# Hybrid SSD and sliding-attention transformer block with grouped top-2 mixture of experts

A Trainium2 kernel in Tile, and a series of changes to it. Each change is traced through the code, then its result is given.

The kernel normalises and projects the tokens in two halves of 512, runs a chunked state-space scan and windowed attention, and projects both back into the residual. `route` then picks a group and two experts per token, and `records_ahead` and `records` use one-hot sums to build per-group token lists. `experts` walks 32 expert pairs: each pair gathers its tokens, runs gate and up products through `pair_in`, the down product through `pair_out`, and adds its rows to group accumulators in `combine`. Tile gives slots by tag and orders readers and writers, while `self.pe`, which calls `keep_in_program_order`, pins chosen instructions in program order. `weave` interleaves companion generators such as `first_slots()` and `records(g)` with the matmuls of `pair_in`, and a final loop serves tokens that exceeded the slot limits.

## The inputs

The reference program's inputs, by name, type and shape:

~~~text
x: float32 [1, 1024, 1024]
norm_mix: float32 [1, 1024]
w_in: float32 [1, 1024, 3856]
conv_w: float32 [1, 4, 1536]
conv_b: float32 [1, 1536]
dt_bias: float32 [1, 16]
a_log: float32 [1, 16]
d_skip: float32 [1, 16]
ssd_norm: float32 [1, 1024]
attn_sinks: float32 [1, 16]
attn_norm: float32 [1, 1024]
w_out: float32 [1, 2048, 1024]
norm_ffn: float32 [1, 1024]
w_router_group: float32 [1, 1024, 8]
w_router_expert: float32 [1, 1024, 64]
w_gate: float32 [1, 64, 1024, 512]
w_up: float32 [1, 64, 1024, 512]
w_down: float32 [1, 64, 512, 1024]
norm_final: float32 [1024]
~~~

## The kernel

This version passes the check below. Parts that the changes do not touch are left out, as marked.

~~~python
from contextlib import ExitStack
import concourse.bass as bass
import concourse.tile as tile
from concourse import mybir
from concourse.bass import ds
from concourse.masks import make_identity
F32 = mybir.dt.float32
F32R = mybir.dt.float32r
BF16 = mybir.dt.bfloat16
I32 = mybir.dt.int32
AF = mybir.ActivationFunctionType
OP = mybir.AluOpType
AX = mybir.AxisListType
PSUM = bass.MemoryType.PSUM
DRAM = bass.MemoryType.DRAM
EPS = 1e-6
D = 1024
SEQ = 1024
HALF = 512
NCH = 4
HEADS = 16
PAIRS = 8
GROUPS = 8
EPG = 8
NEXP = 64
FF = 512
SLOTS = 64
GCAP = 192
ROWS = (128, GCAP - 128)
REC = 19
NOV = 24
NEG = -1.0e30
FAR = 8192.0
C_GMIX, C_GFFN, C_DSK, C_GSSD, C_GATT = 0, 8, 16, 24, 32
C_CW, C_CB, C_ALOG, C_SINK, C_DTB = 40, 88, 100, 116, 132
C_ALL = 133
SLOT = ({"x": (9, 10), "xn": (0, 1, 2, 3), "att": (4, 5, 6, 7), "ssd": (8, 9, 10, 0), "o": (1, 2), "hq": 3},
        {"x": (8, 9), "xn": (4, 5, 6, 7), "att": (3, 1, 2, 0), "ssd": (8, 9, 10, 4), "o": (5, 6), "hq": 7})
ORDER = [(2 * n + e, i) for n in range(NEXP // 2) for i in range(6) for e in range(2)]
ROOM = (None,) * 9 + (8, 9, 3, 1, 2, 0, 10, 4, 5, 6, 7) + (None,) * 1
class Block:
    def __init__(self, ctx, tc, a, out):
        self.ctx, self.tc, self.nc, self.a, self.out = ctx, tc, tc.nc, a, out
    def constants(self):
        nc, tc = self.nc, self.tc
        per, fp = self.per, self.fp
        dram = self.ctx.enter_context(tc.tile_pool(name="dram", bufs=1, space=DRAM))
        self.prm = per.tile([128, C_ALL], F32, name="prm")
        nc.scalar.dma_start(self.prm, self.a["prm"])
        self.ones = self.wp.tile([128, 128], F32, name="ones")
        nc.vector.memset(self.ones, 1.0)
        self.ident = per.tile([128, 128], F32, name="ident")
        make_identity(nc, self.ident)
        self.incl = fp.tile([128, 128], F32, name="incl")
        nc.gpsimd.affine_select(out=self.incl, in_=self.ones, pattern=[[1, 128]], base=0,
                                channel_multiplier=-1, compare_op=OP.is_ge, fill=0.0)
        self.nsink = fp.tile([128, 16], F32, name="nsink")
        nc.vector.tensor_scalar(self.nsink, self.prm[:, C_SINK:C_SINK + 16], -1.0, None, op0=OP.mult)
        self.before = per.tile([128, 128], BF16, name="before")
        nc.gpsimd.affine_select(out=self.before, in_=self.ones, pattern=[[1, 128]], base=-1,
                                channel_multiplier=-1, compare_op=OP.is_ge, fill=0.0)
        self.ones_b = per.tile([128, 128], BF16, name="ones_b")
        nc.vector.memset(self.ones_b, 1.0)
        self.cur = fp.tile([128, 128], I32, name="cur")
        low = fp.tile([128, 128], F32, name="low", tag="sq", bufs=2)
# ... lines 66 to 68 left out
        self.fold = fp.tile([128, HEADS], F32, name="fold")
# ... lines 70 to 72 left out
        self.iota = per.tile([128, 128], F32, name="iota")
        nc.gpsimd.iota(self.iota, pattern=[[1, 128]], base=0, channel_multiplier=0,
                       allow_small_or_imprecise_dtypes=True)
        self.down8 = per.tile([128, 8], F32, name="down8")
        nc.vector.tensor_scalar(self.down8, self.iota[:, 0:8], -1.0, 8.0, op0=OP.mult, op1=OP.add)
        table = fp.tile([1, 1], F32, name="table")
        self.tc.keep_in_program_order(nc.scalar.activation(table, self.ones[0:1, 0:1], AF.Sqrt))
        self.cw = fp.tile([128, 60], F32, name="cw")
        nc.vector.tensor_scalar(self.cw, self.prm[:, C_CW:C_CW + 60], 0.5, None, op0=OP.mult)
        self.member = [self.wp.tile([128, NCH, 72], BF16, name=f"member{i}") for i in range(2)]
        self.rec = per.tile([128, 8, REC], F32, name="rec")
# ... lines 84 to 86 left out
        self.void = per.tile([128, 2, REC], F32, name="void")
# ... lines 88 to 91 left out
        self.eps = per.tile([128, 1], F32, name="eps")
        nc.vector.memset(self.eps, EPS)
        self.place = per.tile([128, 8], F32, name="place")
        self.first = per.tile([128, 8, 2], F32, name="first")
        self.over = per.tile([128, 8, 8], F32, name="over")
        self.ovt = per.tile([1, NOV + 1], I32, name="ovt")
        self.ov_stores = []
        self.hbuf = dram.tile([SEQ, D], F32, name="hbuf")
        self.recs_ov = dram.tile([NOV * SLOTS, REC], F32, name="recs_ov")
        self.acs_d = [dram.tile([64, 128], F32, name=f"acs_d{i}") for i in range(2)]
    def constants_late(self):
        nc = self.nc
        self.wr = self.wp.tile([128, 8, 72], F32, name="wr")
# ... lines 105 to 109 left out
        blank = self.fp.tile([128, n, REC], F32, name="blank", tag="sq", bufs=2)
        nc.gpsimd.memset(blank, 0.0)
        nc.gpsimd.dma_start(self.recs_ov.rearrange("(p n) r -> p n r", p=128), blank)
    def col(self, base, i):
        return self.prm[:, base + i:base + i + 1]
    def rsqrt(self, out, ss, n):
        nc = self.nc
        nc.vector.tensor_scalar(out, ss, 1.0 / n, EPS, op0=OP.mult, op1=OP.add)
        nc.scalar.activation(out, out, AF.Sqrt)
        nc.vector.reciprocal(out, out)
    def half_unit(self, src):
        nc = self.nc
        raw = self.wp.tile([128, 4, 128], F32, name="raw", bufs=3)
        hi = self.wp.tile([128, 4, 128], F32R, name="whi", bufs=3)
        lo = self.wp.tile([128, 4, 128], F32R, name="wlo", bufs=3)
        nc.sync.dma_start(raw, src)
        nc.scalar.activation(hi, raw, AF.Copy)
        nc.gpsimd.tensor_tensor(lo, raw, hi.bitcast(F32), op=OP.subtract)
        return hi, lo
    def pe(self, mm):
        return self.tc.keep_in_program_order(mm)
    def pieces_ahead(self, sources, n=2):
        ready = []
        for src in sources:
            ready.append(self.half_unit(src))
            if len(ready) > n:
                yield ready.pop(0)
        yield from ready
# ... lines 138 to 149 left out
    def mm(self, ps, w, acts, first, last):
        h, l = w
        nk = len(acts)
        for k in range(nk):
            self.nc.tensor.matmul(ps, h[:, k, :], acts[k][:, 0, :], start=first and k == 0, stop=False)
            self.nc.tensor.matmul(ps, h[:, k, :], acts[k][:, 1, :], start=False, stop=False)
        for k in range(nk):
            self.nc.tensor.matmul(ps, l[:, k, :], acts[k][:, 0, :], start=False,
                                  stop=last and k == nk - 1)
    def slot(self, n):
        return self.act.tile([128, 2, 2, HALF], F32R, name="slot", tag=f"s{n}", bufs=1)
    def split_scaled(self, t, u, gain):
        nc = self.nc
        nc.scalar.activation(t[:, 0, :], u, AF.Copy, scale=gain)
        nc.vector.scalar_tensor_tensor(t[:, 1, :], u, gain, t[:, 0, :].bitcast(F32),
                                       op0=OP.mult, op1=OP.subtract)
    def rooms_in(self, hf):
        x = self.x = []
        for n in SLOT[hf]["x"]:
            t = self.slot(n).bitcast(F32)
            x += [t[:, 0, 0], t[:, 0, 1], t[:, 1, 0], t[:, 1, 1]]
        self.squares = self.fp.tile([128, HALF], F32, name="xsq", tag="gsq", bufs=1)
    def tokens_in(self, hf, k):
        self.nc.sync.dma_start(self.x[k], self.a["xT"][k * 128:(k + 1) * 128, hf * HALF:hf * HALF + HALF])
    def norm_rooms(self, hf):
        self.xn = []
        for j in range(4):
            t = self.slot(SLOT[hf]["xn"][j])
            self.xn += [t[:, 0], t[:, 1]]
    def norm_scale(self, k):
        self.nc.vector.scalar_tensor_tensor(self.x[k], self.x[k], self.col(C_GMIX, k), self.row,
                                            op0=OP.mult, op1=OP.mult)
    def norm_split(self, k, eng):
        t = self.xn[k]
        self.nc.scalar.activation(t[:, 0, :], self.x[k], AF.Copy)
        eng.tensor_tensor(t[:, 1, :], self.x[k], t[:, 0, :].bitcast(F32), op=OP.subtract)
    def norm_row(self):
        out = {}
        steps = self.scale_steps(self.squares, D, "row0", out, 0)
        next(steps)
        yield
        next(steps)
        self.row = out[0]
        yield
# ... lines 194 to 216 left out
    def projections(self, units, x, out):
        ready = self.pieces_ahead([self.a["w_in"][u, j] for u in units for j in range(2)])
        for u in units:
            ps = self.ps_a.tile([128, HALF], F32, name="acc")
# ... lines 221 to 226 left out
    def proj_first(self, u):
        ps = self.ps_a.tile([128, HALF], F32, name="acc")
        todo = [(i, k, 0) for k in range(8) for i in range(2)] + [(0, k, 1) for k in range(8)]
        for n, (i, k, lo) in enumerate(todo):
            self.pe(self.nc.tensor.matmul(ps, self.raw_w[k // 4][i][:, k % 4, :], self.xg[k][:, lo, :],
                                          start=n == 0, stop=n == len(todo) - 1))
        return ps
    def keep_warm(self, pool, n):
        ps = pool.tile([128, 128], F32, name="warm", tag="t" if pool is not self.ps_m else "m")
        for _ in range(n):
            self.tc.keep_in_program_order(
                self.nc.tensor.matmul(ps, self.ident, self.ident, start=True, stop=True))
    def conv(self, ps, ct, dst, hf):
# ... lines 240 to 256 left out
        th = self.fp.tile([128, HALF], F32, name="th", tag="th", bufs=1)
        nc.scalar.activation(th, acc, AF.Tanh)
        nc.vector.scalar_tensor_tensor(dst, th, 1.0, acc, op0=OP.add, op1=OP.mult)
    def prepare_ssd(self, hf):
        nc = self.nc
        fp = self.fp
        ps = self.ps_a.tile([128, HALF], F32, name="acc")
        wdt = self.wp.tile([128, 4, 128], F32, name="raw", bufs=3).rearrange("p a (b m) -> p (a b) m", m=32)[:, :8]
# ... lines 265 to 271 left out
        dtT = fp.tile([128, HALF], F32, name="dtT", tag="th", bufs=1)
# ... lines 273 to 276 left out
        pt = self.ps_m.tile([128, 64], F32, name="m")
# ... lines 278 to 280 left out
        if hf == 0:
            self.nega = fp.tile([128, HEADS], F32, name="nega")
# ... lines 283 to 285 left out
        s = [fp.tile([128, 64], F32, name=f"sm{i}", bufs=1) for i in range(5)]
# ... lines 287 to 300 left out
        self.dt = fp.tile([128, NCH, HEADS], F32, name="dt", bufs=1)
# ... lines 302 to 306 left out
        pc = self.ps_m.tile([128, 64], F32, name="m")
        self.pe(nc.tensor.matmul(pc, self.incl, z, start=True, stop=True))
        self.acs = fp.tile([128, NCH, HEADS], F32, name="acs", bufs=1)
        acs = self.acs.rearrange("p c h -> p (c h)")
        nc.vector.tensor_copy(acs, pc)
        byhead = fp.tile([128, HEADS, NCH], F32, name="byhead", bufs=1)
        nc.vector.tensor_copy(byhead, pc.rearrange("p (c h) -> p h c", h=HEADS))
        pe = self.ps_m.tile([128, 64], F32, name="m")
        self.pe(nc.tensor.matmul(pe, self.ones, z, start=True, stop=True))
        self.cdec = fp.tile([128, NCH, HEADS], F32, name="cdec", bufs=1)
        nc.scalar.activation(self.cdec.rearrange("p c h -> p (c h)"), pe, AF.Exp)
        self.dte = fp.tile([128, NCH, HEADS], F32, name="dte", bufs=1)
# ... lines 319 to 322 left out
        pr = self.ps_m.tile([64, 128], F32, name="m")
        self.pe(nc.tensor.transpose(pr, byhead.rearrange("p h c -> p (h c)"), self.ident))
        rows = fp.tile([64, 128], F32, name="rows", bufs=1)
        nc.vector.tensor_copy(rows, pr)
        nc.scalar.dma_start(self.acs_d[hf], rows)
    def prepare_bc(self):
        nc, fp = self.nc, self.fp
        self.cb = fp.tile([128, 2, NCH, 128], F32, name="cb", bufs=1)
        self.Bt = fp.tile([128, 2, NCH, 128], F32, name="Bt", bufs=1)
        for g in range(2):
            pb = self.ps_m.tile([128, NCH, 128], F32, name="m")
# ... lines 334 to 338 left out
            pt = self.ps_m.tile([128, NCH, 128], F32, name="m")
# ... lines 340 to 343 left out
    def ssd_rows(self, hf, i):
# ... lines 345 to 348 left out
        for h in range(2):
            t = fp.tile([128, NCH, 128], F32, name="seg", bufs=3)
# ... lines 351 to 354 left out
        erow = fp.tile([128, NCH, 128], F32, name="erow", tag="erow", bufs=1)
# ... lines 356 to 369 left out
    def ssd_pair(self, i, xs, zs):
        nc, fp = self.nc, self.fp
        g = i // 4
        px = self.ps_m.tile([128, NCH, 128], F32, name="m")
        for c in range(NCH):
            self.pe(nc.tensor.transpose(px[:, c, :], xs[:, c * 128:(c + 1) * 128], self.ident))
        xdt = fp.tile([128, NCH, 2, 64], F32, name="xdt", bufs=1)
# ... lines 377 to 379 left out
        xde = fp.tile([128, NCH, 2, 64], F32, name="xde", bufs=1)
        nc.vector.tensor_tensor(xde, xdt, self.dte[:, :, hs, None].to_broadcast([128, NCH, 2, 64]),
                                op=OP.mult)
        prev = fp.tile([128, NCH, 2, 64], F32, name="prev", bufs=1)
        nc.gpsimd.tensor_copy(prev[:, 0], self.state[:, i, :].rearrange("p (h e) -> p h e", h=2))
        yield
        pst = self.ps_m.tile([128, NCH, 128], F32, name="m")
# ... lines 387 to 396 left out
        po = self.ps_m.tile([128, NCH, 128], F32, name="m")
# ... lines 398 to 400 left out
        pd = self.ps_m.tile([128, NCH, 128], F32, name="m")
# ... lines 402 to 405 left out
        y = fp.tile([128, HALF], F32, name="y", tag="y", bufs=2)
# ... lines 407 to 413 left out
    def add_square(self, acc, u, first, eng=None):
        nc = self.nc
        if first:
            nc.scalar.activation(acc, u, AF.Square)
        else:
            sq = self.fp.tile([128, HALF], F32, name="sq", tag="sq", bufs=2)
            nc.scalar.activation(sq, u, AF.Square)
            (eng or nc.gpsimd).tensor_tensor(acc, acc, sq, op=OP.add)
    def scale_row(self, acc, n, name, columns=False):
        row = self.wp.tile([128, HALF], F32, name=name, bufs=1)
        ps = self.ps_m.tile([128, HALF], F32, name="m")
# ... lines 425 to 432 left out
        r = self.fp.tile([128, NCH], F32, name="rcol", bufs=1)
        self.nc.scalar.activation(r, ps[:, :NCH], AF.Sqrt, bias=self.eps, scale=1.0 / n)
        self.nc.vector.reciprocal(r, r)
        pr = self.ps_m.tile([128, NCH, 128], F32, name="m")
# ... lines 437 to 441 left out
    def scale_steps(self, acc, n, name, rows, key):
        nc = self.nc
        row = self.wp.tile([128, HALF], F32, name=name, bufs=1)
        ps = self.ps_m.tile([128, HALF], F32, name="m")
# ... lines 446 to 448 left out
        r = self.wp.tile([128, NCH], F32, name="rstep", bufs=2)
# ... lines 450 to 452 left out
        pr = self.ps_m.tile([128, NCH, 128], F32, name="m")
# ... lines 454 to 459 left out
    def attention_pair(self, hf, i, q):
        nc, fp = self.nc, self.fp
        T = fp.tile([128, 2, NCH, 129], F32, name="T", bufs=1)
        nc.gpsimd.tensor_copy(T[:, :, :, 128:129],
                              self.nsink[:, 2 * i:2 * i + 2, None, None].to_broadcast([128, 2, NCH, 1]))
        for bp in range(2):
            S = [self.ps_s.tile([128, 2, 256], F32, name="s") for _ in range(2)]
# ... lines 467 to 483 left out
        m = fp.tile([128, 2, NCH], F32, name="amin", bufs=1)
        nc.vector.tensor_reduce(m, T, axis=AX.X, op=OP.min)
        den = fp.tile([128, 2, NCH], F32, name="den", bufs=1)
# ... lines 487 to 497 left out
        for bp in range(2):
            pt = self.ps_m.tile([128, 4, 128], F32, name="m")
# ... lines 500 to 502 left out
            pc = fp.tile([128, 4, 128], F32, name="pc", bufs=1)
            nc.vector.tensor_tensor(pc, pt, self.incl[:, None, :].to_broadcast([128, 4, 128]), op=OP.mult)
            pp = fp.tile([128, 4, 128], F32, name="pp", bufs=1)
            nc.scalar.activation(pp, pt, AF.Copy)
            yield
            if bp == 0:
                o = self.ps_m.tile([128, NCH, 128], F32, name="m")
# ... lines 510 to 523 left out
    def carried(self):
        nc, fp = self.nc, self.fp
        self.hist = fp.tile([128, 12, 3], F32, name="hist", bufs=1)
        self.xb = fp.tile([128, 3 + HALF], F32, name="xb", bufs=1)
        nc.gpsimd.memset(self.xb[:, 0:3], 0.0)
        self.k = fp.tile([128, 128 + HALF], F32, name="k", bufs=1)
        nc.gpsimd.memset(self.k[:, 0:128], 0.0)
        self.v = fp.tile([128, 1 + NCH, 128], F32, name="v", bufs=1)
        nc.gpsimd.memset(self.v[:, 0, :], 0.0)
        self.vd = fp.tile([128, NCH, 128], F32, name="vd", bufs=1)
        self.state = fp.tile([128, PAIRS, 128], F32, name="state", bufs=1)
        nc.gpsimd.memset(self.state, 0.0)
    def mixer(self, hf):
# ... lines 537 to 543 left out
        asq = fp.tile([128, HALF], F32, name="asq", bufs=1)
        self.BT, self.CT = [], []
        q, xs, zs = {}, {}, {}
        def keys(ps):
            if hf == 0:
                with self.tc.high_priority():
                    nc.vector.tensor_tensor(self.k[:, 128:], ps, self.row, op=OP.mult)
            else:
                nc.scalar.activation(self.k[:, 128:], ps, AF.Copy)
        def out(u, ps):
            if u == 0:
                keys(ps)
            elif u == 1:
                self.vT = fp.tile([128, HALF], F32, name="vT", tag="sq", bufs=2)
# ... lines 558 to 562 left out
            elif u < 6:
                j = u - 2
                t = fp.tile([128, HALF], F32, name=f"bc{j}", bufs=1)
                self.conv(ps, 8 + j, t, hf)
                (self.BT if j < 2 else self.CT).append(t)
            else:
                i, what = divmod(u - 6, 3)
                if what == 0:
                    q[i] = fp.tile([128, HALF], F32, name="q", bufs=2)
# ... lines 572 to 576 left out
                elif what == 1:
                    xs[i] = fp.tile([128, HALF], F32, name="xs", bufs=2)
                    self.conv(ps, i, xs[i], hf)
                else:
                    th = fp.tile([128, HALF], F32, name="th", tag="th", bufs=1)
                    t = zs[i] = fp.tile([128, HALF], F32, name="zs", tag="bc0" if i % 2 else "zs", bufs=1)
# ... lines 583 to 590 left out
        def values():
            pt = self.ps_m.tile([128, NCH, 128], F32, name="m")
            for c in range(NCH):
                self.pe(nc.tensor.transpose(pt[:, c, :], self.vT[:, c * 128:(c + 1) * 128], self.ident))
            nc.vector.tensor_copy(self.v[:, 1:, :], pt)
            nc.vector.tensor_tensor(self.vd, self.v[:, 1:, :], self.v[:, 0:NCH, :], op=OP.subtract)
        def gated(i, u, gain):
            if i % 4 == 0:
                self.gsq = fp.tile([128, HALF], F32, name="gsq", tag="gsq", bufs=1)
            self.add_square(self.gsq, u, i % 4 == 0)
            def split():
                if i % 2 == 0:
                    t = self.slot(slots["ssd"][i // 2])
                    ssd.extend([t[:, 0], t[:, 1]])
                self.split_scaled(ssd[i], u, gain)
# ... lines 606 to 609 left out
        def attended(i, ot):
            self.add_square(asq, ot, i == 0)
            if i % 2 == 0:
                t = self.slot(slots["att"][i // 2])
                att.extend([t[:, 0], t[:, 1]])
            self.split_scaled(att[i], ot, self.col(C_GATT, i))
        def play(stream, length, events):
            at = 0
            for place, what in events:
                while at < place and next(stream, self) is not self:
                    at += 1
                what()
            while at < length and next(stream, self) is not self:
                at += 1
# ... lines 624 to 630 left out
        def load(i):
            dec[i] = self.ssd_rows(hf, i)
            next(dec[i])
        early = 92 if hf == 0 else 4
        A = {}
        def scores(i):
            A[i] = self.attention_pair(hf, i, q[i])
            next(A[i])
# ... lines 639 to 649 left out
        G = {}
        for i in range(PAIRS):
            def heads(i=i):
                G[i] = self.ssd_pair(i, xs[i], zs[i])
                next(G[i])
            def scanned(i=i):
                next(G[i])
                gated(i, self.u, self.col(C_GSSD, i))
            def summed(i=i):
                next(A[i])
                attended(i, self.o.rearrange("p c l -> p (c l)"))
# ... lines 661 to 682 left out
    def project_out(self, hf):
# ... lines 684 to 689 left out
        ss = wp.tile([128, NCH, 8], F32, name="ss", bufs=1)
# ... lines 691 to 695 left out
        def out_of(m):
            nonlocal lg
            if m == 0:
                lg = self.ps_s.tile([128, NCH, 72], F32, name="s")
# ... lines 700 to 703 left out
            pt = self.ps_m.tile([128, NCH, 128], F32, name="m")
# ... lines 705 to 711 left out
            for c in range(NCH):
                junk = wp.tile([128, 128], F32, name="junk", bufs=1)
# ... lines 714 to 717 left out
        for part in (0, 2, 1):
# ... lines 719 to 726 left out
            for m in range(8):
                if part == 2 and m == 1:
                    next(self.last_row)
                ps = self.ps_a.tile([128, HALF], F32, name="acc")
                if part == 0:
                    yield from self.mm_steps(ps, next(ready), ssd[:4], True, True)
                elif part == 1:
                    for n, _ in enumerate(self.mm_steps(ps, next(ready), ssd[4:], True, True)):
                        if n == 7 and m:
                            out_of(m - 1)
                else:
# ... lines 738 to 740 left out
                o = ot[m // 4][:, m // 2 % 2, m % 2, :]
                if part == 0:
                    nc.sync.dma_start(o, xs[m, :, sl])
                if part == 1:
                    t = self.tp.tile([128, HALF], F32, name="otmp", tag="sq", bufs=2)
                else:
                    t = hqt[:, m // 2 % 2, m % 2, :]
                with self.tc.high_priority():
                    nc.vector.tensor_tensor(t, ps, rows[part], op=OP.mult)
                nc.vector.tensor_tensor(o, o, t, op=OP.add)
                if hf == 1:
                    self.prefetch(part, m)
                    if part == 2 and m in (3, 6):
                        if m == 3:
                            ahead = self.records_ahead()
                        next(ahead)
                    if part == 1 and m == 0:
                        next(ahead)
                elif part == 2:
                    if m < 4:
                        for k in (2 * m, 2 * m + 1):
# ... lines 762 to 767 left out
                    if m > 4:
                        for k in range(*{5: (0, 3), 6: (3, 6), 7: (6, 8)}[m]):
                            self.norm_scale(k)
                elif part == 1:
                    self.norm_split(m, nc.gpsimd)
        out_of(7)
        if hf == 1:
            self.prefetch(3, 0)
        steps = self.route(hf, lg, ss)
        next(steps)
        if hf == 0:
            self.finish_route = lambda: next(steps, None)
        else:
            next(steps)
            ps = self.ps_s.tile([128, 1], F32, name="s")
            for _ in self.first_sums(1, ps):
                pass
            self.first_idx = self.per.tile([128, 1], I32, name="first_idx")
# ... lines 786 to 788 left out
    def route(self, hf, lg, ss):
        nc, wp = self.nc, self.wp
        def t3(name, n):
            return wp.tile([128, NCH, n], F32, name=name, bufs=1)
        def bc(x, n):
            return x.to_broadcast([128, NCH, n])
        def first_max(x, one, top):
# ... lines 796 to 804 left out
        def own_group(dst, x64):
            w = wp.tile([128, NCH, 8, 8], F32, name="own", bufs=1)
            nc.vector.tensor_tensor(w, x64.rearrange("p c (g e) -> p c g e", g=8),
                                    oneg[:, :, :, None].to_broadcast([128, NCH, 8, 8]), op=OP.mult)
            nc.vector.tensor_reduce(dst, w.rearrange("p c g e -> p c e g"), axis=AX.X, op=OP.add)
        half = slice(NCH * hf, NCH * hf + NCH)
        rec = self.rec[:, half, :]
        Lg, Le = lg[:, :, 0:8], lg[:, :, 8:72]
        oneg, topg = t3("oneg", 8), t3("topg", 1)
        lin, one1, one2 = t3("lin", 8), t3("one1", 8), t3("one2", 8)
        v1, v2 = t3("v1", 1), t3("v2", 1)
        loc = t3("loc", 8)
        A = self.member[hf]
        with self.tc.high_priority():
            gi = first_max(Lg, oneg, topg)
            own_group(lin, Le)
            first_max(lin, one1, v1)
            nc.vector.scalar_tensor_tensor(lin, one1, NEG, lin, op0=OP.mult, op1=OP.add)
            first_max(lin, one2, v2)
            nc.vector.tensor_tensor(loc, one1, one2, op=OP.add)
            nc.vector.tensor_tensor(A[:, :, 0:64].rearrange("p c (g e) -> p c g e", g=8),
# ... lines 826 to 829 left out
        rk = self.ps_m.tile([128, NCH, 72], F32, name="m")
# ... lines 831 to 839 left out
        if hf == 1:
            self.keep_warm(self.ps_m, 5)
        gsel, g2, rg, bad = t3("gsel", 1), t3("g2", 8), t3("rg", 1), t3("bad", 1)
        pos = rec[:, :, 3:11]
        sel = nc.vector.tensor_scalar(gsel, gi, -float(GCAP), 8.0 * GCAP, op0=OP.mult, op1=OP.add)
        if hf == 1:
            self.pe(sel)
        with self.tc.high_priority():
            own_group(lin, rk[:, :, 0:64])
            nc.vector.scalar_tensor_tensor(pos, lin, 1.0, loc, op0=OP.add, op1=OP.mult)
            nc.vector.tensor_tensor(g2, rk[:, :, 64:72], oneg, op=OP.mult)
            nc.vector.tensor_reduce(rg, g2, axis=AX.X, op=OP.add)
            nc.vector.tensor_reduce(bad, pos, axis=AX.X, op=OP.max)
            nc.vector.tensor_scalar(bad, bad, float(SLOTS) + 0.5, None, op0=OP.is_ge)
            nc.vector.scalar_tensor_tensor(bad, rg, float(GCAP) - 0.5, bad, op0=OP.is_ge, op1=OP.max)
            one0 = t3("one0", 1)
            nc.vector.scalar_tensor_tensor(one0, bad, 0.5, oneg[:, :, 0:1], op0=OP.is_lt, op1=OP.mult)
            nc.vector.tensor_tensor(self.first[:, half, :], pos[:, :, 0:2], bc(one0, 2), op=OP.mult)
        if hf == 1:
            yield
        nc.vector.tensor_tensor(rg, gsel, rg, op=OP.add)
        nc.vector.scalar_tensor_tensor(self.place[:, half, None], bad, FAR, rg, op0=OP.mult, op1=OP.add)
        s1 = rec[:, :, 2:3]
        behind = self.pe if hf == 1 else (lambda ins: ins)
        behind(nc.vector.tensor_reduce(s1, ss, axis=AX.X, op=OP.add))
        pe = t3("pe", 8)
        behind(nc.vector.tensor_tensor(pe, Lg, bc(topg, 8), op=OP.subtract))
        behind(nc.vector.tensor_tensor(v2, v2, v1, op=OP.subtract))
        self.rsqrt(s1, s1, D)
        nc.vector.tensor_tensor(pe, pe, bc(s1, 8), op=OP.mult)
        nc.scalar.activation(pe, pe, AF.Exp)
        pg = t3("pg", 1)
        nc.vector.tensor_reduce(pg, pe, axis=AX.X, op=OP.add)
        nc.vector.reciprocal(pg, pg)
        nc.vector.tensor_tensor(v2, v2, s1, op=OP.mult)
        nc.scalar.activation(v2, v2, AF.Exp)
        nc.vector.tensor_scalar(v1, v2, 1.0, None, op0=OP.add)
        nc.vector.reciprocal(v1, v1)
        nc.vector.tensor_tensor(v1, v1, pg, op=OP.mult)
        nc.vector.tensor_tensor(v2, v2, v1, op=OP.mult)
        gate = rec[:, :, 11:19]
        nc.vector.tensor_tensor(gate, one1, bc(v1, 8), op=OP.mult)
        nc.vector.tensor_tensor(g2, one2, bc(v2, 8), op=OP.mult)
        nc.vector.tensor_tensor(gate, gate, g2, op=OP.add)
        nc.vector.tensor_tensor(self.over[:, half, :], oneg, bc(bad, 8), op=OP.mult)
    def run(self):
        tc, ctx = self.tc, self.ctx
        self.per = ctx.enter_context(tc.tile_pool(name="per", bufs=1))
        self.act = ctx.enter_context(tc.tile_pool(name="actp", bufs=1, side="right"))
        dense = ExitStack()
        self.wp = dense.enter_context(tc.tile_pool(name="wp", bufs=1, side="right"))
        self.ps_a = dense.enter_context(tc.tile_pool(name="ps_a", bufs=2, space=PSUM))
        self.ps_s = dense.enter_context(tc.tile_pool(name="ps_s", bufs=2, space=PSUM))
        self.ps_m = dense.enter_context(tc.tile_pool(name="ps_m", bufs=4, space=PSUM))
        front = ExitStack()
        self.fp = front.enter_context(tc.tile_pool(name="front", bufs=1))
# ... lines 896 to 906 left out
        self.wl = ctx.enter_context(tc.tile_pool(name="wl", bufs=1, reuse_waits="tile"))
        self.tp = dense.enter_context(tc.tile_pool(name="late", bufs=1, side="right"))
# ... lines 909 to 914 left out
    def load(self, e, i, queue=None):
        n = self.nw % len(ROOM)
        self.nw += 1
        if ROOM[n] is None:
            pool = self.wl if n < 9 else self.mp
            t = pool.tile([128, 2048], F32, name="wt", tag=f"wt{n}", bufs=1)
        else:
            t = self.act.tile([128, 2048], F32, name="wt", tag=f"s{ROOM[n]}", bufs=1)
# ... lines 923 to 932 left out
        self.chunks.append(t)
    def prefetch(self, part, m):
        have = {0: 0, 2: m, 1: 9 + m // 2, 3: len(ROOM) - 3}[part]
        while len(self.chunks) < have:
            self.load(*ORDER[self.nw], self.nc.sync)
    def weights(self, e, i):
        while len(self.chunks) < 2:
            self.load(e, 2 * i + len(self.chunks))
        a, b = self.chunks.pop(0), self.chunks.pop(0)
        return [t.rearrange("p (a n) -> p a n", a=2 if i == 2 else 4) for t in (a, b)]
    def record_sums(self, pool, tag, ps, g, t, q, halves):
        nc, n = self.nc, ROWS[t]
        for half in halves:
            at = self.place[:, NCH * half:NCH * half + NCH]
            if g or t:
                at = pool.tile([128, NCH], F32, name="at", bufs=4)
                nc.vector.tensor_scalar(at, self.place[:, NCH * half:NCH * half + NCH],
                                        -float(g * GCAP + 128 * t), None, op0=OP.add)
            oh = pool.tile([128, NCH, n], F32, name=f"roh{t}", tag=tag or f"roh{t}", bufs=2 if tag == "xe" else 1)
# ... lines 952 to 959 left out
    def first_sums(self, half, ps):
        nc = self.nc
        oh = self.tp.tile([128, NCH, 2, SLOTS], F32, name="oh0", bufs=1)
# ... lines 963 to 970 left out
    def records_ahead(self):
        nc = self.nc
        ps = self.ps_s.tile([128, 2, REC], F32, name="s")
        self.ahead = self.per.tile([128, 2, REC], F32, name="ahead")
        self.ahead_no = self.per.tile([128, 1], F32, name="ahead_no")
        first = self.ps_s.tile([128, 1], F32, name="s")
        steps = [self.first_sums(0, first)]
        steps += [self.record_sums(self.tp, None, ps, 0, t, slice(0, n), (0,)) for t, n in enumerate(ROWS)]
        for g in steps:
            next(g)
        yield
        for g in steps:
            next(g, None)
        yield
        nc.vector.tensor_copy(self.ahead_no, first)
        for t, n in enumerate(ROWS):
            q = slice(0, n)
            nc.vector.tensor_tensor(self.ahead[q, t, :], ps[q, t, :], self.void[q, t, :], op=OP.add)
        yield
    def records(self, g):
        nc, mp = self.nc, self.mp
        ps = self.ps_t.tile([128, 2, REC], F32, name="t")
        rt = mp.tile([128, 2, REC], F32, name="rt", bufs=3)
        idx = mp.tile([128, 2], I32, name="idx", bufs=3)
        for t, n in enumerate(ROWS):
            q = slice(0, n)
            yield from self.record_sums(mp, "xe" if t and not g else "ye", ps, g, t, q, (0, 1) if g else (1,))
            base = self.void[q, t, :] if g else self.ahead[q, t, :]
            with self.tc.high_priority():
                nc.vector.tensor_tensor(rt[q, t, :], ps[q, t, :], base, op=OP.add)
            nc.vector.tensor_scalar(idx[q, t:t + 1], rt[q, t, 0:1], FAR, None, op0=OP.add)
        self.recs[g] = rt, idx
    def weave(self, main, *others, every=3):
        n = 0
        others = list(others)
        for _ in main:
            n += 1
            if n % every == 0 and others:
                if next(others[0], self) is self:
                    others.pop(0)
        for o in others:
            for _ in o:
                pass
    def slots(self, n):
        nc, mp = self.nc, self.mp
        g, pr = divmod(n, 4)
        rt = self.recs[g][0]
        oh = mp.tile([128, 2, 2, SLOTS], F32, name="oh", bufs=1)
        for t, rows in enumerate(ROWS):
            q, shape = slice(0, rows), [rows, 2, SLOTS]
            nc.vector.tensor_tensor(oh[q, t], self.iota[q, None, :SLOTS].to_broadcast(shape),
                                    rt[q, t, 3 + 2 * pr:5 + 2 * pr, None].to_broadcast(shape), op=OP.is_equal)
        return n, rt, oh
    def slot_infos(self, n, rt, oh):
        nc, mp = self.nc, self.mp
        pr = n % 4
        ps = self.ps_t.tile([128, REC], F32, name="t")
        for t, rows in enumerate(ROWS):
            q = slice(0, rows)
            self.pe(nc.tensor.matmul(ps, oh[q, t].rearrange("p e s -> p (e s)"), rt[q, t, :],
                                     start=t == 0, stop=t == 1))
        idx = mp.tile([128, 1], I32, name="sidx", bufs=3)
        nc.vector.tensor_scalar(idx, ps[:, 0:1], FAR, None, op0=OP.add)
        info = mp.tile([128, 3], F32, name="info", bufs=3)
# ... lines 1035 to 1040 left out
        GT = mp.tile([128, GCAP], F32, name="GT", bufs=2)
        nc.vector.tensor_scalar(GT, self.rowno, info[:, 0:1], 0.5, op0=OP.is_equal, op1=OP.mult)
        return idx, info, GT
    def gather(self, n, idx):
        self.nc.gpsimd.indirect_dma_start(
            out=self.xg[n % 2], out_offset=None, in_=self.hbuf,
            in_offset=bass.IndirectOffsetOnAxis(ap=idx, axis=0),
            bounds_check=SEQ - 1, oob_is_err=False)
    def channels(self, n, xe, k4):
        nc = self.nc
        ps = self.ps_t.tile([128, 4, 2 * SLOTS], F32, name="t")
# ... lines 1052 to 1057 left out
    def xe_tile(self):
        return self.mp.tile([128, 8, 2 * SLOTS], F32, name="xe", bufs=2)
    def piece(self, a):
        if not self.chunks:
            self.load(*ORDER[self.nw])
        return self.chunks.pop(0).rearrange("p (a n) -> p a n", a=a)
    def bank(self):
        self.nbank += 1
        return self.ps_w.tile([128, 512], F32, name="w", tag=f"w{self.nbank % 3}")
    def pair_in(self, xe, ps):
        for h in range(2):
            w = [self.piece(4) for _ in range(2)]
            for k in range(4):
                for e in range(2):
                    self.pe(self.nc.tensor.matmul(
                        ps[64 * e:64 * e + 64, :], xe[:, 4 * h + k, SLOTS * e:SLOTS * e + SLOTS],
                        w[e][:, k, :], start=h == k == 0, stop=h == 1 and k == 3))
                yield
    def gate_act(self, pg, info):
        sh = self.mp.tile([128, 2, FF], F32, name="sh", bufs=1)
        self.nc.scalar.activation(sh[:, 0], pg, AF.Silu, scale=info[:, 1:2])
        return sh
    def hidden(self, sh, pu, info):
        nc = self.nc
        hid = sh[:, 1].rearrange("q (c p) -> q c p", c=4)
        for j in range(2):
            cols = slice(256 * j, 256 * j + 256)
            nc.vector.scalar_tensor_tensor(hid[:, 2 * j:2 * j + 2, :],
                                           pu[:, cols].rearrange("q (p a) -> q a p", a=2), info[:, 1:2],
                                           sh[:, 0, cols].rearrange("q (p a) -> q a p", a=2),
                                           op0=OP.mult, op1=OP.mult)
        return hid
    def hidden_rows(self, hid):
        nc = self.nc
        pt = self.ps_t.tile([128, 4, 128], F32, name="t")
        for c in range(4):
            self.pe(nc.tensor.transpose(pt[:, c, :], hid[:, c, :], self.ident))
        hT = self.mp.tile([128, 4, 128], F32, name="hTe", bufs=1)
        for j in range(2):
            nc.vector.tensor_copy(hT[:, 2 * j:2 * j + 2], pt[:, 2 * j:2 * j + 2])
        return hT
    def pair_out(self, n, hT, info):
        nc, mp = self.nc, self.mp
        ps = [self.bank() for _ in range(2)]
        for j in range(2):
            w = [self.piece(2) for _ in range(2)]
            for a in range(2):
                for half in range(2):
                    for e in range(2):
                        self.pe(nc.tensor.matmul(ps[half][64 * e:64 * e + 64, :],
                                                 hT[:, 2 * j + a, 64 * e:64 * e + 64],
                                                 w[e][:, a, 512 * half:512 * half + 512],
                                                 start=j == a == 0, stop=j == a == 1))
        y = mp.tile([128, D], F32, name="ye", tag="ye", bufs=1)
        for half, o in enumerate(self.halves(self.xg[n % 2])):
            v = lambda t: t.rearrange("q (p k) -> q p k", k=8)
            nc.vector.scalar_tensor_tensor(v(y[:, 512 * half:512 * half + 512]), v(ps[half]), info[:, 2:3], o,
                                           op0=OP.mult, op1=OP.add)
        return y
    def combine(self, n, acc, GT, y):
        pr = n % 4
        for t, rows in enumerate(ROWS):
            for half in range(2):
                self.pe(self.nc.tensor.matmul(acc[t][half], GT[:, 128 * t:128 * t + rows],
                                              y[:, 512 * half:512 * half + 512],
                                              start=pr == 0, stop=pr == 3))
    def finish(self, n, acc):
        g = n // 4
        last = g + 1 == GROUPS
        for t, rows in enumerate(ROWS):
            done = self.mp.tile([128, D], F32, name="done", tag="xe" if t else "ye", bufs=2 if t else 1)
            self.finish_rows([o.rearrange("q (p k) -> q p k", k=8) for o in acc[t]],
                             self.recs[g][1][:rows, t:t + 1], slice(0, rows), done,
                             self.mp.tile([128, 512], F32, name="junk", bufs=1), last)
    def expert_hidden(self, x, wg, wu):
        nc, mp = self.nc, self.mp
        pg = self.ps_g.tile([128, 2, 256], F32, name="g")
        for w, half in ((wg, 0), (wu, 1)):
            for k in range(8):
                for j in range(2):
                    nc.tensor.matmul(pg[64 * j:64 * j + 64, half, :], x[:, k, :],
                                     w[k // 4][:, k % 4, 256 * j:256 * j + 256], start=k == 0, stop=k == 7)
        sil = mp.tile([128, 256], F32, name="sil", tag="goh", bufs=1)
        nc.scalar.activation(sil, pg[:, 0, :], AF.Silu)
        hid = mp.tile([128, 2, 128], F32, name="hid", bufs=1)
        nc.vector.tensor_tensor(hid, sil.rearrange("q (p a) -> q a p", a=2),
                                pg[:, 1, :].rearrange("q (p a) -> q a p", a=2), op=OP.mult)
        pt = self.ps_t.tile([128, 2, 2, SLOTS], F32, name="t")
        for a in range(2):
            nc.tensor.transpose(pt[:, a].rearrange("p j s -> p (j s)"), hid[:, a, :], self.ident)
        hT = mp.tile([128, 2, 2, SLOTS], F32, name="hTe", bufs=2)
        nc.vector.tensor_copy(hT, pt)
        return hT
    def expert_out(self, hT, wd):
        pd = self.ps_d.tile([128, 512], F32, name="d")
        for n in range(4):
            j, a = divmod(n, 2)
            for half in range(2):
                self.nc.tensor.matmul(pd[64 * half:64 * half + 64, :], hT[:, a, j, :],
                                      wd[j][:, a, 512 * half:512 * half + 512], start=n == 0, stop=n == 3)
        return pd
    def halves(self, h):
        o = h.rearrange("q (k p) -> q p k", k=8)
        return o[:, 0:64, :], o[:, 64:128, :]
    def scatter(self, dst, idx, src, n, group):
        st = self.nc.gpsimd.indirect_dma_start(
            out=dst, out_offset=bass.IndirectOffsetOnAxis(ap=idx, axis=0), in_=src, in_offset=None,
            bounds_check=n - 1, oob_is_err=False)
        for other in group:
            self.tc.declare_no_dep(st.ins, other.ins, reason="rows of other tokens")
        group.append(st)
    def finish_rows(self, parts, idx, q, y, junk, last):
        nc, mp = self.nc, self.mp
        s = mp.tile([128, 2], F32, name="sfin", bufs=2)
# ... lines 1172 to 1188 left out
    def experts(self, ctx):
        nc, tc = self.nc, self.tc
        self.mp = ctx.enter_context(tc.tile_pool(name="mp", bufs=1, side="right", reuse_waits="tile"))
        self.ps_t = ctx.enter_context(tc.tile_pool(name="ps_t", bufs=2, space=PSUM))
        self.ps_c = ctx.enter_context(tc.tile_pool(name="ps_c", bufs=1, space=PSUM))
        self.ps_w = ctx.enter_context(tc.tile_pool(name="ps_w", bufs=1, space=PSUM))
        mp = self.mp
        self.xg = [mp.tile([128, D], F32, name=f"xg{i}") for i in range(2)]
        for h in self.xg:
            nc.gpsimd.memset(h, 0.0)
        self.rowno = mp.tile([128, GCAP], F32, name="rowno")
        nc.gpsimd.iota(self.rowno, pattern=[[1, GCAP]], base=0, channel_multiplier=0,
                       allow_small_or_imprecise_dtypes=True)
        self.warm = mp.tile([1, 1], F32, name="warm")
# ... lines 1203 to 1209 left out
        self.gfin = mp.tile([128, D], F32, name="gfin")
        nc.scalar.dma_start(self.gfin, self.a["gfin"][None].to_broadcast([128, D]))
        nc.vector.memset(self.ovt, 0)
        self.keep_warm(self.ps_t, 6)
        xe = self.xe_tile()
        for k4 in (0, 4):
            self.channels(0, xe, k4)
        def first_slots():
            yield from self.records(0)
            for n in range(2):
                toks[n] = self.slot_infos(*self.slots(n))
                yield
            self.gather(1, toks[1][0])
        pairs = 4 * GROUPS
        acc, before = None, None
        for n in range(pairs):
            g, pr = divmod(n, 4)
            if 0 < n < pairs - 1:
                self.gather(n + 1, toks[n + 1][0])
            pg = self.bank()
            gate = self.pair_in(xe, pg)
            if n + 1 == pairs:
                for _ in range(4):
                    next(gate)
                self.combine(*before)
            self.weave(gate, *([first_slots()] if n == 0 else []), every=2)
            _, info, GT = toks.pop(n)
            if before and n + 1 < pairs:
                self.combine(*before)
            sh = self.gate_act(pg, info)
            pu = self.bank()
            self.weave(self.pair_in(xe, pu), *([self.records(1)] if n == 0 else []),
                       *([self.records(g + 2)] if pr == 1 and g + 2 < GROUPS else []))
            todo = self.slots(n + 2) if n + 2 < pairs else None
            hid = self.hidden(sh, pu, info)
            if n + 1 < pairs:
                xe = self.xe_tile()
                self.channels(n + 1, xe, 0)
            hT = self.hidden_rows(hid)
            if n + 1 < pairs:
                self.channels(n + 1, xe, 4)
            else:
                tc.keep_in_program_order(nc.scalar.activation(self.warm, self.warm, AF.Sqrt))
            if todo:
                toks[n + 2] = self.slot_infos(*todo)
            if before and pr == 0:
                self.finish(*before[:2])
                tc.keep_in_program_order(nc.scalar.activation(self.warm, self.warm, AF.Silu))
            y = self.pair_out(n, hT, info)
            if pr == 0:
                a0, a1, a2 = [self.ps_c.tile([128, 512], F32, name=f"c{i}") for i in range(3)]
                acc = [(a0, a1), (a2[0:64], a2[64:128])]
            if pr == 0 and g == 1:
                self.overflow_table()
            before = (n, acc, GT, y)
        self.combine(*before)
        self.finish(*before[:2])
    def overflow_table(self):
        nc, mp = self.nc, self.mp
        def t(name, *n, dt=F32):
            nonlocal used
            size, at = 1, used
            for k in n:
                size *= k
# ... lines 1274 to 1278 left out
        room = mp.tile([128, 1024], F32, name="room", tag="xe", bufs=2)
# ... lines 1280 to 1286 left out
        rk = self.ps_t.tile([128, 9, 8], F32, name="t")
        nc.tensor.matmul(rk, self.ones_b, cum, start=True, stop=False, skip_group_check=True)
        nc.tensor.matmul(rk[:, :8, :], self.before, ob, start=False, stop=True, skip_group_check=True)
        R = t("oR", 9, 8)
# ... lines 1291 to 1326 left out
    def overflow(self):
        nc, tc = self.nc, self.tc
        mp = self.mp = self.ctx.enter_context(tc.tile_pool(name="ovp", bufs=1, side="right"))
        self.ps_g = self.ctx.enter_context(tc.tile_pool(name="po_g", bufs=2, space=PSUM))
        self.ps_d = self.ctx.enter_context(tc.tile_pool(name="po_d", bufs=2, space=PSUM))
        self.ps_t = self.ctx.enter_context(tc.tile_pool(name="po_t", bufs=2, space=PSUM))
        blocks = nc.values_load(self.ovt[0:1, NOV:NOV + 1], min_val=0, max_val=NOV)
        with tc.For_i(0, blocks, 1) as i:
            gid = nc.values_load(self.ovt[0:1, 0:1], engines=(mybir.EngineType.SP,), min_val=0, max_val=7)
            self.gfin = mp.tile([128, D], F32, name="gfin", bufs=1)
            nc.scalar.dma_start(self.gfin, self.a["gfin"][None].to_broadcast([128, D]))
            rt = mp.tile([64, REC], F32, name="ort", bufs=1)
            nc.sync.dma_start(rt, self.recs_ov[ds(i * SLOTS, SLOTS), :])
            idx = mp.tile([64, 1], I32, name="oidx", bufs=1)
            nc.vector.tensor_scalar(idx, rt[:, 0:1], FAR, None, op0=OP.add)
            hg = mp.tile([64, D], F32, name="ohg", bufs=1)
# ... lines 1343 to 1346 left out
            tg = mp.tile([64, D], F32, name="otg", bufs=1)
            nc.scalar.activation(tg, hg, AF.Copy, scale=rt[:, 2:3])
            x = mp.tile([128, 8, SLOTS], F32, name="ox", bufs=1)
            for k in range(8):
                pt = self.ps_t.tile([128, SLOTS], F32, name="t")
                nc.tensor.transpose(pt, tg[:, 128 * k:128 * k + 128], self.ident[:64, :64])
                nc.vector.tensor_scalar(x[:, k, :], pt, self.col(C_GFFN, k), None, op0=OP.mult)
            for le in range(EPG):
# ... lines 1355 to 1357 left out
                y = mp.tile([64, D], F32, name="oy", bufs=1)
# ... lines 1359 to 1365 left out
            self.finish_rows(self.halves(hg), idx, slice(0, 64), tg,
                             mp.tile([64, 512], F32, name="junk", bufs=1), True)
            nxt = mp.tile([1, NOV], I32, name="onxt", bufs=1)
# ... lines 1369 to 1416 left out
def kernel(**inputs):
# ... lines 1418 to 1423 left out
    for name, arr in arrays.items():
        feeds[f"in_{name}_dram"] = arr
        aps[name] = nc.dram_tensor(f"in_{name}_dram", arr.shape, mybir.dt.from_np(arr.dtype),
                                   kind="ExternalInput").ap()
    out = nc.dram_tensor("out_0_dram", (SEQ, D), F32, kind="ExternalOutput").ap()
# ... lines 1429 to 1433 left out
~~~

## The check

Each version is built for the chip and then run in the instruction-level simulator with its race detector on. The run must end, and the outputs must be finite and agree with the reference within bounds. A version can fail by a data race (a PSUM bank conflict among them), a semaphore race, a deadlock, NaN or inf, wrong values, a read of memory that it has not written, or a refusal by the build. The simulator fills memory that was never written with NaN and refuses most reads of bytes that still belong to an earlier tile. Tile gives a tile its slot at its first write; tiles of one tag take their slots in the order in which the code first writes them, while other ready work may be reordered; a deadlock over slots is found when the kernel is built.

## Change 1, to the kernel above

~~~diff
--- before.py
+++ after.py
@@ -1005,7 +1005,7 @@
         others = list(others)
         for _ in main:
             n += 1
-            if n % every == 0 and others:
+            if n % 3 == 0 and others:
                 if next(others[0], self) is self:
                     others.pop(0)
         for o in others:
@@ -1116,11 +1116,13 @@
         return y
     def combine(self, n, acc, GT, y):
         pr = n % 4
+        at = 0
         for t, rows in enumerate(ROWS):
             for half in range(2):
-                self.pe(self.nc.tensor.matmul(acc[t][half], GT[:, 128 * t:128 * t + rows],
+                self.pe(self.nc.tensor.matmul(acc[t][half], GT[:, at:at + rows],
                                               y[:, 512 * half:512 * half + 512],
                                               start=pr == 0, stop=pr == 3))
+            at += rows
     def finish(self, n, acc):
         g = n // 4
         last = g + 1 == GROUPS
~~~

The change makes weave advance its first companion generator at every third step, whatever every says, and has combine slice GT from a running offset at. Two things are to be checked: whether first_slots(), stepped at that spacing and then drained, can get its "ye", "xe" and ps_t slots under PE program order, and whether at equals the first GT column belonging to acc[t] for each entry of ROWS.

`pair_in` yields 2 × 4 = 8 times, so `n % 3 == 0` advances `first_slots()` after steps 3 and 6, and `for o in others:` drains the rest before `toks.pop(n)`. For g = 0 `records` passes only half 1, so there is one one-hot tile per entry of `ROWS`: the first tagged "ye" with one slot, the second tagged "xe" with two slots, one of them held by pair 0's `xe`. The next users of these tags, `records(1)`, pair 1's `xe` and the `y` of `pair_out`, are all issued after the drain.

Between the steps the PE instructions are only `pair_in` matmuls. They write a `ps_w` bank, read `xe` and weights, and take no `ps_t` slot. None reads a result of `first_slots()`, so no PE instruction ahead of its sums waits for them. The other printed `weave` call already uses `every=3`.

`ROWS` is (128, 64). `at` is 0 for both halves of t = 0, then `at += rows` makes it 128 for t = 1. The slices are 0:128 and 128:192, equal to `128 * t` onward, and end at `GCAP`.

Verdict: it passes the check.

Result: the version passed the check.

## Change 2, to the kernel above

This one passes the check and is taken as given; a later change starts from it.

~~~diff
--- before.py
+++ after.py
@@ -841,9 +841,9 @@
             self.keep_warm(self.ps_m, 5)
         gsel, g2, rg, bad = t3("gsel", 1), t3("g2", 8), t3("rg", 1), t3("bad", 1)
         pos = rec[:, :, 3:11]
-        sel = nc.vector.tensor_scalar(gsel, gi, -float(GCAP), 8.0 * GCAP, op0=OP.mult, op1=OP.add)
+        behind = nc.vector.tensor_scalar(gsel, gi, -float(GCAP), 8.0 * GCAP, op0=OP.mult, op1=OP.add)
         if hf == 1:
-            self.pe(sel)
+            self.pe(behind)
         with self.tc.high_priority():
             own_group(lin, rk[:, :, 0:64])
             nc.vector.scalar_tensor_tensor(pos, lin, 1.0, loc, op0=OP.add, op1=OP.mult)
~~~

## Change 3, to the kernel above

~~~diff
--- before.py
+++ after.py
@@ -754,7 +754,7 @@
                         if m == 3:
                             ahead = self.records_ahead()
                         next(ahead)
-                    if part == 1 and m == 0:
+                    if part == 1 and m == 1:
                         next(ahead)
                 elif part == 2:
                     if m < 4:
~~~

The change moves the third next(ahead) in project_out from m == 0 to m == 1 of part 1. Two things are to be checked: whether lg, first written in out_of(0), can get one of the two ps_s slots given when ps and first of records_ahead are last read, and whether ahead and ahead_no are complete before anything reads them.

`ps` and `first` of `records_ahead` fill both `ps_s` slots. The generators in `steps` are advanced in part 2 at m = 3 and m = 6. The third step holds the last readers: `nc.vector.tensor_copy(self.ahead_no, first)` and two additions into `self.ahead`. `out_of(0)` runs inside the m = 1 matmuls of part 1 at `n == 7`, so the code now writes `lg` before it issues those reads.

The three readers are vector instructions that are not passed to `self.pe`. They need the sums issued in part 2 and `self.void`, and they write `per` tiles under tags of their own. None of them waits for `lg` or for PE work behind it. Tile may run them as ready work while `lg` waits, and the first writes of the `ps_s` tag keep their order.

`records_ahead` has three `yield` lines and still receives three `next(ahead)` calls. Parts run in the order (0, 2, 1), so m = 1 of part 1 precedes `out_of(7)`, `route` and the `records(0)` that reads `self.ahead`. Both tiles are written before any printed reader is issued.

Verdict: it passes the check.

Result: the version passed the check.

## Change 4, on top of change 2

~~~diff
--- before.py
+++ after.py
@@ -754,7 +754,7 @@
                         if m == 3:
                             ahead = self.records_ahead()
                         next(ahead)
-                    if part == 1 and m == 0:
+                    if part == 1 and m == 1:
                         next(ahead)
                 elif part == 2:
                     if m < 4:
@@ -1232,14 +1232,13 @@
                 for _ in range(4):
                     next(gate)
                 self.combine(*before)
-            self.weave(gate, *([first_slots()] if n == 0 else []), every=2)
+            self.weave(gate, *({0: [first_slots()], 1: [self.records(1)]}.get(n, [])), every=2 if n == 0 else 3)
             _, info, GT = toks.pop(n)
             if before and n + 1 < pairs:
                 self.combine(*before)
             sh = self.gate_act(pg, info)
             pu = self.bank()
-            self.weave(self.pair_in(xe, pu), *([self.records(1)] if n == 0 else []),
-                       *([self.records(g + 2)] if pr == 1 and g + 2 < GROUPS else []))
+            self.weave(self.pair_in(xe, pu), *([self.records(g + 2)] if pr == 1 and g + 2 < GROUPS else []))
             todo = self.slots(n + 2) if n + 2 < pairs else None
             hid = self.hidden(sh, pu, info)
             if n + 1 < pairs:
~~~

The change moves the third next(ahead) to m == 1 of part 1, and records(1) to the gate weave of pair 1. Two things are to be checked: whether lg can get a ps_s slot in out_of(0), given when ps and first are last read, and whether records(1) can get the "ye" slot, given where combine(*before) reads y in PE program order.

`ps` and `first` fill the two `ps_s` slots, and `out_of(0)` now writes `lg` before the third `next(ahead)` in the code. Their last readers, one `tensor_copy` and two additions, are vector instructions outside `self.pe`. They need only sums issued in part 2 and `self.void`, so Tile can run them while `lg` waits. This place holds.

The tag "ye" has one slot. `pair_out` of pair 0 puts `y` there, and its readers are the four matmuls of `combine(*before)`, called at n = 1 after the gate weave. That weave now steps `records(1)` at gate steps 3 and 6 and drains it before returning. With g = 1, all four one-hot tiles are tagged "ye".

The first one-hot tile waits for `y` to be released. `y` waits for `combine(*before)`. Those matmuls stand in PE program order behind the matmul that sums the one-hot tile into `ps` (in the lines of `record_sums` left out), and that matmul waits for the tile. The circle is closed: the four `at` slots stay held, both `GT` slots stay with pairs 0 and 1, and the later gate matmuls never free their weights.

Verdict: it deadlocks.

Result: the version deadlocked.

~~~text
DeadlockException: Deadlock detected!
Tile at_7646 (needed by I-7647, InstTensorScalarPtr from kernel.py::949) is waiting for a slot of tag 'at' (without tag= or offset=, a tile's tag is its name) of pool 'mp' (bufs=4); all of that tag's slots are held by at_7584, at_7598, at_7612, at_7620.
Tile GT_7545 (needed by I-7546, InstTensorScalarPtr from kernel.py::1042) is waiting for a slot of tag 'GT' (without tag= or offset=, a tile's tag is its name) of pool 'mp' (bufs=2); all of that tag's slots are held by GT_7466, GT_7485.
Tile roh0_7586 (needed by I-7587, InstTensorTensor from kernel.py::952) is waiting for a slot of tag 'ye' of pool 'mp' (bufs=1); all of that tag's slots are held by ye_7565.
[cut]
~~~
